# A change to a kernel

A Trainium2 kernel in raw Bass. Each change is traced through the code before it is run; then its result is given, and at the end why.

## The inputs

From the reference program:

~~~python
D_MODEL = 1024
BATCH = 1
SEQ = 256
DEPTH = 2
DEC_BATCH = 8
DEC_SEQ = 1
PAST_LEN = 1024
PAGE_SIZE = 128
HEAD_DIM = 128
ROPE_THETA = 500000.0
EPS = 1e-6
QBLK = 128
NEG = -1e30
N_EVEN = (DEPTH + 1) // 2
N_ODD = DEPTH // 2
A_HEADS = 4
A_QK_DIM = HEAD_DIM // 2
A_WIDTH = A_HEADS * HEAD_DIM
B_HEADS = 4
B_WIDTH = B_HEADS * HEAD_DIM
IDX_HEADS = 4
IDX_DIM = 64
IDX_TOPK = 256
C_HEADS = 4
C_WIDTH = C_HEADS * HEAD_DIM
CMP_BLK = 32
CMP_STRIDE = 16
CMP_HIDDEN = 256
SEL_BLK = 64
N_SEL = 16
C_WINDOW = 512
FORCE_BONUS = 1e4
D_PAIRS = ((128, 1), (512, 4), (2048, 16))
D_HEADS = 4
D_WIDTH = D_HEADS * HEAD_DIM
EVEN_SPLITS = (A_WIDTH, A_WIDTH, A_WIDTH, A_WIDTH, B_WIDTH, HEAD_DIM, HEAD_DIM, B_WIDTH, IDX_HEADS * IDX_DIM, IDX_DIM, IDX_HEADS)
E_EVEN = sum(EVEN_SPLITS)
ODD_SPLITS = (C_WIDTH, HEAD_DIM, HEAD_DIM, HEAD_DIM, HEAD_DIM, HEAD_DIM, HEAD_DIM, 3 * C_HEADS, C_WIDTH) + (D_WIDTH,) * (3 * len(D_PAIRS)) + (D_WIDTH,)
E_ODD = sum(ODD_SPLITS)
~~~

The reference program's inputs, by name, type and shape:

~~~text
x_prompt: float32 [1, 256, 1024]
x_sample: float32 [8, 1, 1024]
cache_a_k: float32 [1, 80, 128, 4, 2, 64]
cache_a_v: float32 [1, 80, 128, 4, 128]
cache_b_k: float32 [1, 80, 128, 128]
cache_b_v: float32 [1, 80, 128, 128]
cache_b_idx: float32 [1, 80, 128, 64]
cache_c_cmp_k: float32 [1, 80, 128, 128]
cache_c_cmp_v: float32 [1, 80, 128, 128]
cache_c_sel_k: float32 [1, 80, 128, 128]
cache_c_sel_v: float32 [1, 80, 128, 128]
state_c_win_k: float32 [1, 8, 512, 128]
state_c_win_v: float32 [1, 8, 512, 128]
state_d_k0: float32 [1, 8, 128, 4, 128]
state_d_v0: float32 [1, 8, 128, 4, 128]
state_d_k1: float32 [1, 8, 512, 4, 128]
state_d_v1: float32 [1, 8, 512, 4, 128]
state_d_k2: float32 [1, 8, 1024, 4, 128]
state_d_v2: float32 [1, 8, 1024, 4, 128]
page_table: int32 [8, 8]
pre_norm: float32 [2, 1024]
post_norm: float32 [2, 1024]
w_in_even: float32 [1, 1024, 3652]
w_out_even: float32 [1, 1024, 1024]
diff_lambda: float32 [1, 4, 64]
w_in_odd: float32 [1, 1024, 6924]
w_out_odd: float32 [1, 1024, 1024]
cmp_pos: float32 [1, 2, 32, 128]
cmp_w1: float32 [1, 2, 32, 128, 256]
cmp_w2: float32 [1, 2, 256, 128]
~~~

## The kernel

This version passes the check below. Parts that the changes do not touch are left out, as marked.

~~~python
import math
from contextlib import ExitStack
import numpy as np
import concourse.bass as bass
from concourse import mybir
F32 = mybir.dt.float32
I32 = mybir.dt.int32
ALU = mybir.AluOpType
ACT = mybir.ActivationFunctionType
AX = mybir.AxisListType
D = 1024
KT = D // 128
HD = 128
H = 4
NB = 8
# ... lines 16 to 25 left out
E_EVEN = 3652
# ... lines 27 to 54 left out
def constants():
# ... lines 56 to 87 left out
    put("one8", np.eye(8))
# ... lines 89 to 98 left out
EVEN_CHUNKS = [[(EVEN["qi"], 324)], [(EVEN["qa"], 512)], [(EVEN["ka"], 512)], [(EVEN["va"], 512)],
               [(EVEN["qb"], 512)], [(EVEN["kb"], 256)], [(EVEN["ga"], 512)], [(EVEN["gb"], 512)]]
def odd_chunks():
    o = ODD
    cs = [[(o["qc"], 512)], [(o["kcr"], 512)], [(o["kwin"], 268)], [(o["gc"], 512)]]
    for g in range(3):
        cs += [[(o[f"qd{g}"], 512)], [(o[f"kd{g}"], 512)]]
# ... lines 106 to 121 left out
ZE, ZO, PAIRED = columns()
def z_of(name, h):
    return ZO[name] + h // 2 * 1024 + h % 2 * 128
CHUNK_Z = ([cs[0][0] for cs in EVEN_CHUNKS],
           [ZO["qc"], ZO["kcr"], ZO["kwin"], ZO["gc"]] + [ZO[f"{k}d{g}"] for g in range(3) for k in "qk"]
           + [PAIRED + 512 * i for i in range(4)])
GATED = ({6: (0, 512), 7: (0, 512)}, {3: (0, 512), 11: (256, 256), 13: (256, 256)})
ROPED = ({0: (("qi", 5, 64, 8),), 1: (("qa", 8, 64, 8),), 2: (("ka", 8, 64, 8),), 4: (("qb", 4, 128, 16),),
# ... lines 130 to 133 left out
TILES = dict(idx=8, b=8, c=8, w=4)
# ... lines 135 to 137 left out
def shared(kind):
    return ([("own", kind)] + [("keys", kind, s) for s in range(TILES[kind] + 1)] + [("soft", kind), ("turn", kind)]
            + [("values", kind, s) for s in range(NB // PER_VALUES[kind])] + [("spread", kind)])
# ... lines 141 to 147 left out
def decode(order, steps, n):
    for _ in range(n):
        order.append(steps.pop(0))
        if steps and steps[0][0] == "soft":
            order.append(steps.pop(0))
def even_order():
    order = [("xn", 0, 0), ("xn", 0, 1), ("turn_x", 0, 0)]
    keys = [("keys", "idx", s) for s in range(TILES["idx"] + 1)]
    products = [(b, half) for b in range(NB) for half in range(2)]
    def product():
        b, half = products.pop(0)
        return [("score_a", b, half)] + ([("bcast", b + 1)] if half == 0 and 0 < b < NB - 1 else [])
# ... lines 160 to 166 stand in the diff
            7: keys[4:5] + [("index_scores",)] + keys[5:6],
            8: keys[6:7] + [("top_prompt", 4)] + product(),
            9: keys[7:8] + [("top_prompt", 4)] + product(),
            10: keys[8:9] + [("top_prompt", 4)] + product(),
            11: [("index_sum", 0), ("top_prompt", 4)] + product(),
            12: [("index_sum", 1), ("top_mask",)] + product(),
            13: [("top", 1)] + product() + [("new_a",)],
            14: [("top", 1)] + product() + [("own_a",)],
# ... lines 175 to 188 left out
    first = {16: [("combine", 7), ("output", 6)] + product(),
             17: [("query", "b"), ("probs", 7)],
# ... lines 191 to 201 left out
    values = [("a_values", b, half) for b in range(NB) for half in range(2)]
    for b in range(NB):
        order += [("cache", 1, b)] + ([("a_turn",)] if b == 2 else []) + ([("top", 1)] if b > 3 else [])
        order += [values.pop(0)] if b > 4 else []
    order += [("gelu", 0, 1)]
    steps = [("compress", 1, r) for r in BLK_ORDER]
    keys = [("keys", "b", s) for s in range(TILES["b"] + 1)]
    side = {7: [("second", 0, 0)], 8: [("second", 0, 1)], 10: [("kc_turn",)], 12: [("mixed", 0, 0), ("turn_mix", 0, 0)],
            13: [("spread", "a"), ("kept",)], 14: [("mixed", 0, 1), ("turn_mix", 0, 1), ("a_norm", 2), ("own_mask",)],
            15: [("hid_out", 1), ("mask_keys", 1), ("soft", "b")]}
    tops = [2] * 10 + [1] * 4
    for i in range(16):
        for j in (0, 1):
            order.append(steps[2 * i + j])
            if 6 <= i < 15 and j:
                order.append(keys.pop(0))
            if (i, j) == (15, 0):
                order.append(("mask_keys", 0))
        order += ([("top", tops[i])] if i < len(tops) else []) + ([values.pop(0)] if values else [])
        order += side.get(i, [])
    assert not keys
    order += [("gelu", 1, 0), ("out_rows", 0, 0, 0), ("turn", "b"), ("gelu", 1, 1), ("out_rows", 0, 0, 1)]
    order += [("values", "b", s) for s in range(4)]
    order += [("second", 1, 0), ("second", 1, 1), ("spread", "b"), ("mixed", 0, 2), ("out_rows", 0, 1, 0),
# ... lines 226 to 229 left out
def odd_order():
    dec = ([("query", "c"), ("cmp_scores",), ("cmp_turn",), ("cmp_values",), ("spread", "cmp"), ("key", "c")]
           + shared("c") + [("key", "w")] + shared("w") + [("d_scores",), ("d_turn",)]
           + [("d_values", g, s) for g in range(3) for s in range(2)] + [("d_new_values",), ("spread", "d")])
    take = {3: (1, 0), 4: (1, 0), 5: (1, 0), 6: (1, 0), 7: (1, 0), 8: (2, 1), 9: (1, 1), 10: (1, 1), 11: (1, 1),
            12: (1, 1), 13: (1, 0), 14: (1, 1), 15: (1, 1), 16: (2, 0), 17: (1, 1), 18: (1, 1), 19: (1, 1), 20: (1, 0),
            21: (1, 1), 22: (1, 0), 24: (1, 0), 25: (1, 0), 26: (1, 1), 27: (2, 2), 28: (2, 0)}
# ... lines 237 to 244 stand in the diff
    middle = {4: 0, 19: 4, 21: 7, 23: 10, 25: 13}
    order = []
    for gap in range(30):
        i, t = gap // 2, gap % 2
        if i <= LAST[1]:
            if gap == 1:
                order += [("turn_x", 1, 1), ("xn", 1, 2)]
# ... lines 252 to 269 left out
        self.full, self.free, self.view, self.banks = full, free, view, banks
        self.made = self.read = 0
    def claim(self, k=1):
        at = self.made % self.banks
        assert at + k <= self.banks
        self.made += k
        self.filling = self.view[:, at * 512:(at + k) * 512]
        return max(0, self.made - self.banks)
# ... lines 278 to 282 left out
def ap(view, *dims, at=0):
    return bass.AP(view.tensor, view.offset + at, [list(view.ap[0])] + [list(d) for d in dims])
def build(nc, ins, outs):
    ctx = ExitStack()
    with ctx:
        def sb(name, shape, dt=F32):
            return ctx.enter_context(nc.sbuf_tensor(name, shape, dt))
# ... lines 290 to 294 left out
        const = sb("const", [128, N_CONST])
        def C(name, rows=128):
            at, n = CONST[name]
            return const[0:rows, at:at + n]
        CAUSAL = [C("causal1")[:, 128:256], C("causal1")]
        DIL = [ap(C("dil1")[:, 128:129], [256, 3], [1, 128]), ap(C("dil1")[:, 0:1], [256, 3], [1, 256])]
        ring = sb("ring", [128, 6 * PART])
        Z = sb("Z", [128, 3 * E_ODD])
        XB = sb("XB", [128, 2048 + KT * 8])
        xT = XB[:, 0:2048].rearrange("p (k c) -> p k c", k=KT)
        xTs = XB[:, 2048:2048 + KT * 8].rearrange("p (k c) -> p k c", k=KT)
        X = sb("X", [128, 3, D])
        NW = sb("NW", [128, D])
# ... lines 308 to 313 stand in the diff
        KC = sb("KC", [128, 1540])
        kcT = KC[:, 0:512].rearrange("p (b c) -> p b c", b=NB)
        VC = KC[0:64, 512:1536].rearrange("p (b d) -> p b d", b=NB)
        posr = KC[0:64, 0:128]
        work = KC[0:8, 512:1537]
        SR = [flat[:, 0:1040], KC[:, 0:1040]]
        IR = flat[:, 0:1040]
# ... lines 321 to 324 left out
        SM = sb("SM", [128, 2, 768])
# ... lines 326 to 329 left out
        PT = sb("PT", [128, 768])
        GS = sb("GS", [8, 512])
        BM = sb("BM", [128, 384])
        masks = [BM[:, 0:128], BM[:, 128:384]]
        kcTp = sb("kcTp", [128, 16])
        VCp = sb("VCp", [16, HD])
        posT = sb("posT", [128, 64])
        W2 = sb("W2", [128, 2, 2, HD])
        bias1 = sb("bias1", [128, 2, 2])
        lamr = SA[:, 0:256]
        lam = sb("lam", [128, 8])
        coef = sb("coef", [64, 2])
        stat = sb("stat", [128, 80])
        small = sb("small", [128, 64])
        PN = sb("PN", [128, 3, 8])
        PNT = sb("PNT", [8, 3, 64])
        RT = sb("RT", [128, 256])
        table = sb("table", [8, NB], I32)
        tablef = sb("tablef", [8, NB])
        index = sb("index", [128, NB], I32)
        index2 = sb("index2", [128, 2, NB], I32)
        psum = ctx.enter_context(nc.psum_tensor("psum", [128, 8 * 512], F32))
        T = Ring(sem("T_full"), sem("T_free"), psum[:, 0:1024], 2)
        S = Ring(sem("S_full"), sem("S_free"), psum[:, 1024:2048], 2)
# ... lines 354 to 356 left out
        zt = {0: [Z[:, t * E_EVEN:(t + 1) * E_EVEN] for t in range(3)],
# ... lines 358 to 362 left out
        queries = [kc_rows[:, 0:512], kc_rows[:, 512:1024]]
# ... lines 364 to 368 left out
        for event in ORDER:
            if event[0] in ("score_a", "score_d"):
# ... lines 371 to 427 left out
        def rows_of(event):
            kind, a = event[0], event[1:]
            if kind == "cache":
                j = a[1] // 2
                cache = ins["cache_c_cmp_v" if a[0] else "cache_c_cmp_k"]
                return [(f"rows{a[0]}_{j}", whole(cache, range(2 * j, 2 * j + 2), 1024))]
            if kind == "keys" and a[1] < TILES[a[0]]:
# ... lines 435 to 439 left out
                cache = ins["cache_b_k" if a[0] == "b" else "cache_c_sel_k"]
# ... lines 441 to 443 left out
            if kind == "values":
                cache = ins["cache_b_v" if a[0] == "b" else "cache_c_sel_v"]
# ... lines 446 to 491 left out
        level, seen, marks, latest = {}, {}, {}, [None, 0]
# ... lines 493 to 499 left out
        def mark(name, s, value):
            marks[name] = (s, value)
# ... lines 502 to 606 left out
        for group in zip(moved("d_k2", 512) + moved("d_v2", 512), moved("d_k0", 512) + moved("d_v0", 512),
                         moved("d_k1", 512) + moved("d_v1", 512), moved("c_win_k", 128) + moved("c_win_v", 128)):
# ... lines 609 to 611 left out
        def stream(eng, name, parts):
# ... lines 613 to 616 left out
            for part in parts:
# ... lines 618 to 627 left out
                elif part[0] == "half":
                    _, cache, b, half, at, n = part
# ... lines 630 to 633 left out
                else:
                    _, cache, b, at, n = part
# ... lines 636 to 646 left out
        def _(pe):
            mm = nc.tensor.matmul
            turned, used = {}, [0]
            def tr(out, in_):
                n = in_.shape[0]
                return nc.tensor.transpose(out, in_, C("ident", n)[:, 0:n])
            def roped(name, t):
                pe.wait_ge(sem("roped"), roped_at[name, t])
# ... lines 655 to 659 left out
            def pos():
                pe.wait_ge(sem("extra_in"), 48)
                pe.wait_ge(T.free, T.claim())
                tr(T.filling[:, 0:64], posr).then_inc(T.full, 1)
# ... lines 664 to 682 left out
            def prompt_rows(t, w, n):
                pe.wait_ge(T.free, turned["x", t])
# ... lines 685 to 690 left out
            def decode_rows_of(w, n):
                pe.wait_ge(T.free, turned["x", 2])
# ... lines 693 to 713 left out
            def cache(kv, b):
# ... lines 715 to 727 left out
            def compress(kv, r):
                name = f"w1s{kv}_{r // 16}"
                if r == BLK_ORDER[0]:
                    pe.wait_ge(T.free, turned["rows", kv])
# ... lines 732 to 743 left out
                if r == CB - 1:
                    last.then_inc(sem("w1_used"), 1)
                    release(name, sem("w1_used"), kv + 1)
                    mark(("upper_done", kv), sem("w1_used"), kv + 1)
# ... lines 748 to 780 left out
            def scores(n):
                u = units[n]
                for d in u["deps"]:
                    pe.wait_ge(T.free, turned["prep", d])
                if u["kind"] == "cmp":
                    pe.wait_ge(T.free, turned["key_prompt"])
                pe.wait_ge(S.free, S.claim(u["banks"]))
# ... lines 788 to 790 left out
                last.then_inc(S.full, u["banks"])
# ... lines 792 to 810 left out
            def output(n):
                u = units[n]
                pe.wait_ge(T.free, turned["probs", n])
# ... lines 814 to 824 left out
            def index_turn():
# ... lines 826 to 841 left out
            def index_scores():
                pe.wait_ge(T.free, turned["index"])
                for t in (0, 1):
                    nk = 128 * (t + 1)
                    for j in (0, 1):
                        pe.wait_ge(S.free, S.claim())
# ... lines 848 to 852 left out
                        last.then_inc(S.full, 1)
# ... lines 854 to 858 left out
            def query(kind):
# ... lines 860 to 871 left out
            def key(kind):
# ... lines 873 to 876 left out
                tr(tp[0:HD, 0:8], zt[1][2][0:8, k:k + HD]).then_inc(T.full, 1)
                turned["key", kind] = T.made
            def own(kind):
                w = 64 if kind == "idx" else HD
                pe.wait_ge(T.free, turned["key", kind])
# ... lines 882 to 891 left out
            def keys(kind, s):
                w = 64 if kind == "idx" else HD
                if s >= 1:
# ... lines 895 to 902 left out
                    pe.wait_ge(T.free, turned["keys", kind, s - 1])
# ... lines 904 to 909 left out
                    else:
                        last.then_inc(sem("keys_used"), 1)
                        used[0] += 1
                        mark(("keys_used", kind, s - 1), sem("keys_used"), used[0])
                if s < TILES[kind]:
                    half, j, pair = s // 4, s // 2 % 2, s % 2
                    name = f"idxk{half}" if kind == "idx" else f"{kind}k{half}_{j}"
                    per = NB if kind == "idx" else 4
                    pe.wait_ge(*arrival[name])
                    slot = slot_of(name)
                    for two in range(2):
                        pe.wait_ge(T.free, T.claim())
                        tp = T.filling
                        for i in range(4):
                            c = ((4 * j + 2 * two + i // 2) % per * 4 + 2 * pair + i % 2) * w
                            last = tr(tp[0:w, i * 128:(i + 1) * 128], slot[:, c:c + w])
                        last.then_inc(T.full, 1)
                    turned["keys", kind, s] = T.made
                    if s % 4 == 3 or kind != "idx" and s % 2:
                        release(name, T.full, T.made)
            def index_sum(half):
                pe.wait_ge(sem("relu_rows"), 1)
                pe.wait_ge(O.free, O.claim())
                mm(O.filling[0:8, :], small[:, 16:24], IR[:, half * 512:(half + 1) * 512],
                   start=True, stop=True).then_inc(O.full, 1)
                if half:
                    pe.wait_ge(O.free, O.claim())
                    mm(O.filling[0:8, 0:1], small[:, 16:24], IR[:, 1024:1025], start=True, stop=True)\
                        .then_inc(O.full, 1)
            def own_mask():
                pe.wait_ge(sem("kept"), 1)
                pe.wait_ge(O.free, O.claim())
                mm(O.filling[:, 0:1], C("e128", 8), small[0:8, 50:51], start=True, stop=True).then_inc(O.full, 1)
            def mask_keys(half):
                pe.wait_ge(sem("kept"), 1)
                pe.wait_ge(O.free, O.claim())
                mm(O.filling[:, :], C("e128", 8), kept_keys[:, half * 512:(half + 1) * 512],
                   start=True, stop=True).then_inc(O.full, 1)
            def dec_new_T(rows, n):
                pe.wait_ge(T.free, T.claim())
                tp = T.filling
                for g in range(n):
                    last = tr(tp[0:8, g * rows:(g + 1) * rows], PN[0:rows, g, :])
                last.then_inc(T.full, 1)
            def turn(kind):
                sr = SR[0] if kind == "b" else SR[1]
                pe.wait_ge(sem("dec_probs"), due("pe", "dec_probs"))
                for r in range(TILES[kind]):
# ... lines 958 to 960 left out
                    last = tr(tp[:, r % 4 * 128:r % 4 * 128 + 128], sr[:, r * 128:(r + 1) * 128])
# ... lines 962 to 964 left out
            def values(kind, s):
                tiles, per = TILES[kind], PER_VALUES[kind]
                l, v, i = value_of[kind]
                if s == 0:
# ... lines 969 to 971 left out
                    mm(DB.filling[0:32, 0:HD], PNT[0:8, 0, 0:32], zt[l][2][0:8, v:v + HD], start=True, stop=False)
# ... lines 973 to 976 left out
                for b in range(per * s, per * s + per):
                    for r in range(tiles):
                        c = ((b % per) * tiles + r) * HD
                        g = 32 * (r % 4)
                        last = mm(out[g:g + 32, 0:HD], PD[:, r * 256 + b * 32:r * 256 + b * 32 + 32],
# ... lines 982 to 984 left out
                    last.then_inc(DB.full, 1)
                    release(name, DB.full, DB.made)
                else:
                    last.then_inc(sem("values_used"), 1)
                    turned["values"] = turned.get("values", 0) + 1
                    release(name, sem("values_used"), turned["values"])
            def spread(kind):
# ... lines 992 to 1002 stand in the diff
                mm(O.filling[0:64, 0:8], C("e64", 8), small[0:8, 32:40], start=True, stop=True).then_inc(O.full, 1)
            def a_scores():
                pe.wait_ge(sem("scored"), n_products)
                for half in range(2):
                    pe.wait_ge(DB.free, DB.claim())
                    for j in range(4):
                        r = half * 4 + j
                        last = tr(DB.filling[0:64, j * 128:(j + 1) * 128], SA[:, r * 64:(r + 1) * 64])
                    last.then_inc(DB.full, 1)
            def a_turn():
# ... lines 1013 to 1015 left out
                for r in range(ROWS):
                    last = tr(tp[:, r * 64:(r + 1) * 64], SRA[:, r * 128:(r + 1) * 128])
                last.then_inc(T.full, 1)
                dec_new_T(64, 1)
            def a_values(b, half):
                if b + half == 0:
                    pe.wait_ge(sem("pd_pairs"), 1)
                    pe.wait_ge(S.free, S.claim(2))
                    mm(S.filling[0:32, 0:512], PNT[0:8, 1, 0:32], zt[0][2][0:8, ZE["va"]:ZE["va"] + 512],
# ... lines 1025 to 1028 left out
                for j in range(4):
                    r, g = half * 4 + j, 32 * j
                    last = mm(S.filling[g:g + 32, 0:512], PD[:, r * 256 + b * 32:r * 256 + b * 32 + 32],
                              slot[:, j * 512:(j + 1) * 512], start=b + half == 0 and j > 0,
                              stop=b == NB - 1 and half == 1)
                if b == NB - 1 and half == 1:
                    last.then_inc(S.full, 2)
                    release(name, S.full, S.made)
# ... lines 1037 to 1039 left out
            def fold_in():
# ... lines 1041 to 1043 left out
                for j in range(4):
                    c = ZO["kcr"] if j < 2 else ZO["vcr"]
                    last = tr(tp[:, j * 128:(j + 1) * 128], zt[1][j % 2][:, c:c + 128])
                last.then_inc(T.full, 1)
                turned["fold"] = T.made
            def fold(kv, half):
                pe.wait_ge(T.free, turned["fold"])
                pe.wait_ge(O.free, O.claim())
                out = O.filling
                for r in range(16 * half, 16 * half + 16):
# ... lines 1054 to 1059 left out
                    last = mm(out[g:g + NC_P, 0:CH], ap(QK[:, 5, at:at + 1], [CS, NC_P]),
# ... lines 1061 to 1066 left out
            def hidden(kv):
# ... lines 1068 to 1070 left out
                for h in range(2):
                    last = mm(out[:, h * 16:h * 16 + NC_P], PT[:, 512 + h * 128:512 + (h + 1) * 128],
                              C("fold")[:, 0:NC_P], start=True, stop=True)
                last.then_inc(T.full, 1)
            def second_prompt(kv):
                pe.wait_ge(sem("gelu"), due("pe", "gelu"))
                pe.wait_ge(O.free, O.claim())
                for h in range(2):
                    last = mm(O.filling[0:NC_P, 0:HD], BM[:, h * 16:h * 16 + NC_P], W2[:, kv, h, :],
                              start=h == 0, stop=h == 1)
                last.then_inc(O.full, 1)
            def key_prompt():
                pe.wait_ge(sem("kcp_roped"), 1)
                pe.wait_ge(T.free, T.claim())
                tr(T.filling[:, 0:NC_P], BM[0:NC_P, 128:256]).then_inc(T.full, 1)
                turned["key_prompt"] = T.made
            def cmp_scores():
                pe.wait_ge(T.free, turned["query"])
                pe.wait_ge(DB.free, DB.claim())
                out = DB.filling
                for b in range(NB):
                    last = mm(out[0:32, 0:NC_S], QD[:, b, :], kcT[:, b, 0:NC_S], start=b == 0, stop=b == NB - 1)
                last.then_inc(DB.full, 1)
            def cmp_turn():
                pe.wait_ge(sem("dec_probs"), due("pe", "dec_probs"))
                pe.wait_ge(T.free, T.claim())
                tr(T.filling[0:NC_S, 0:32], SRC[:, 0:NC_S]).then_inc(T.full, 1)
            def cmp_values():
                pe.wait_ge(sem("imp_in"), 1)
                pe.wait_ge(O.free, O.claim())
                mm(O.filling[0:8, 0:NSEL], small[0:NC_S, 24:32], C("overlap", NC_S), start=True, stop=True)\
                    .then_inc(O.full, 1)
                pe.wait_ge(sem("dec_pd"), due("pe", "dec_pd"))
                pe.wait_ge(DB.free, DB.claim())
                out = DB.filling
                for b in range(NB):
                    g = 32 * (b % 4)
                    last = mm(out[g:g + 32, 0:HD], PD[0:NC_S, b * 32:b * 32 + 32], VC[0:NC_S, b, :],
# ... lines 1109 to 1120 stand in the diff
                mm(O.filling[0:32, 0:12], C("e32", 8), small[0:8, 32:44], start=True, stop=True).then_inc(O.full, 1)
                pe.wait_ge(sem("scored"), n_scored)
                pe.wait_ge(DB.free, DB.claim())
                for g in range(3):
                    last = tr(DB.filling[0:32, g * 128:g * 128 + DN[g]], SA[0:DN[g], g * 32:(g + 1) * 32])
                last.then_inc(DB.full, 1)
            def d_turn():
# ... lines 1128 to 1130 left out
                for g in range(3):
                    last = tr(tp[0:DN[g], g * 32:(g + 1) * 32], SR[1][0:32, g * 128:g * 128 + DN[g]])
                last.then_inc(T.full, 1)
                dec_new_T(32, 3)
            def d_values(g, j):
# ... lines 1136 to 1142 left out
                for b in range(4 * j, 4 * j + 4):
                    c = 32 * (b % 4)
                    last = mm(DB.filling[c:c + 32, :], PD[0:n, g * 256 + b * 32:g * 256 + b * 32 + 32],
# ... lines 1146 to 1149 left out
            def d_new_values():
                pe.wait_ge(P.free, copied[1, LAST[1], 2][1])
                for k in range(3):
                    v = z_of(f"vd{k}", 0)
                    last = mm(DB.filling[32 * k:32 * k + 32, :], PNT[0:8, k, 0:32],
                              ap(zt[1][2][0:8, v:v + 1], [1024, 2], [1, 256]), start=False, stop=True)
                last.then_inc(DB.full, 1)
            stages = dict(index=do_index, pos=pos, turn_x=turn_x, turn_mix=turn_mix, rows=rows, decode_rows=decode_rows,
                          out_rows=out_rows, out_decode_rows=out_decode_rows, cache=cache, compress=compress, second=second,
# ... lines 1159 to 1165 stand in the diff
                          d_scores=d_scores, d_turn=d_turn, d_values=d_values, d_new_values=d_new_values)
            for event in ORDER:
                if event[0] in stages:
                    stages[event[0]](*event[1:])
        @block.scalar
        def _(eng):
            act = nc.scalar.activation
            copy = nc.scalar.copy
            asked = []
            def t_copy(dst, src):
                copy(dst, src).then_inc(T.free, 1)
                eng.wait_ge(T.free, count(T.free))
            def t_arrive():
                eng.wait_ge(T.full, T.arrive())
                return T.reading
# ... lines 1181 to 1196 left out
            def to_xT(t):
                n = TOK[t][1]
                for half in range(2):
                    tp = t_arrive()
# ... lines 1201 to 1204 left out
                    t_copy(dst, ap(tp[:, 0:1], [128, 4], [1, n]))
# ... lines 1206 to 1213 left out
            def pos():
                tp = t_arrive()
                t_copy(posT[:, :], tp[:, 0:64])
# ... lines 1217 to 1221 left out
            def copy_z(l, i, t):
# ... lines 1223 to 1228 left out
                z, c, width = zt[l][t][0:n], CHUNK_Z[l][i], chunk_width(l, i)
# ... lines 1230 to 1242 left out
                mark(("z", l, i, t), P.free, level[P.free.name])
# ... lines 1244 to 1296 left out
            def cache(kv, b):
# ... lines 1298 to 1302 left out
            def compress(kv, r):
                if r == CB - 1:
                    eng.wait_ge(*marks["upper_done", kv])
# ... lines 1306 to 1331 left out
            def do_prep(l, k):
                p = preps[l][k]
                tp = t_arrive()
                if p["after"] is not None:
                    eng.wait_ge(*marks["qk", p["after"]])
                if (l, k) == (0, 0):
                    eng.wait_ge(*marks["index_scores"])
                w = 128 * len(p["blocks"])
                t_copy(QK[0:p["rows"], p["slot"], 0:w], tp[0:p["rows"], 0:w])
            def scores(n):
                u = units[n]
                nk = u["nk"]
                eng.wait_ge(*marks["softened", n])
# ... lines 1345 to 1352 left out
            def probs(n):
                u = units[n]
                blocks = u["pmaps"] * u["kt"]
                for i0 in range(0, blocks, 4):
                    k = min(4, blocks - i0)
                    tp = t_arrive()
                    if i0 == 0 and n:
                        eng.wait_ge(*marks["o", n - 1])
                    t_copy(PT[0:u["kw"], i0 * 128:(i0 + k) * 128], tp[0:u["kw"], 0:k * 128])
            def index_turn():
                for j in range(3):
                    tp = t_arrive()
                    w = 512 if j < 2 else 256
                    t_copy(QK[0:64, 3 + j, 0:w], tp[0:64, 0:w])
            def query(kind):
                w = 64 if kind == "idx" else HD
                tp = t_arrive()
                if asked:
                    eng.wait_ge(*marks["keys_used", asked[-1], TILES[asked[-1]] - 1])
                    eng.wait_ge(*marks["own_used", asked[-1]])
                asked.append("w" if kind == "c" else kind)
                signal = T.free if kind == "c" else sem("act_chain")
                copy(ap(QD[0:w, 0, 0:1], [36, NB], [1, H]), ap(tp[0:w, 0:1], [1, NB], [8, H])).then_inc(signal, 1)
                eng.wait_ge(signal, count(signal))
                if kind != "c":
                    t_copy(KN[0:w, :], tp[0:w, 32:40])
            def key(kind):
                tp = t_arrive()
                if kind == "w":
                    eng.wait_ge(*marks["own_used", "c"])
                t_copy(KN[:, :], tp[:, 0:8])
            def keys(kind, s):
                w = 64 if kind == "idx" else HD
                if s < TILES[kind]:
                    for two in range(2):
                        tp = t_arrive()
                        if two == 0 and s:
                            eng.wait_ge(*marks["keys_used", kind, s - 1])
                        t_copy(NW[0:w, two * 512:(two + 1) * 512], tp[0:w, :])
# ... lines 1392 to 1396 left out
            def soft(kind):
                dec_exp(128, TILES[kind] * 128 + 1, SR[0] if kind == "b" else SR[1])
            def dec_new(rows, n, s):
                tp = t_arrive()
                t_copy(PNT[:, 0:n, 0:rows], ap(tp[0:8, 0:1], [rows, n], [1, rows]))
                eng.sem_inc(sem(s), 1)
                count(sem(s))
            def turn(kind):
                eng.wait_ge(sem("pd_zero"), due("act", "pd_zero"))
                for r in range(0, TILES[kind], 4):
                    tp = t_arrive()
                    for j in (0, 1):
                        signal = T.free if j else sem("act_chain")
                        copy(ap(PD[:, r * 256 + 144 * j:r * 256 + 144 * j + 1], [256, 4], [36, 4], [1, H]),
                             ap(tp[:, 16 * j:16 * j + 1], [128, 4], [36, 4], [1, H])).then_inc(signal, 1)
                        eng.wait_ge(signal, count(signal))
                tp = t_arrive()
                for j in (0, 1):
                    signal = T.free if j else sem("act_chain")
                    copy(ap(PNT[:, 0, 16 * j:16 * j + 1], [4, 4], [1, H]), ap(tp[0:8, 16 * j:16 * j + 1], [36, 4], [1, H]))\
                        .then_inc(signal, 1)
# ... lines 1418 to 1423 stand in the diff
                    eng.wait_ge(sem("scored"), scored_at["score_a", b - 2, 1])
                t_copy(queries[b % 2], tp[:, :])
                mark(("bcast", b), T.free, level[T.free.name])
            def a_scores():
                dec_exp(64, 1025, SRA)
            def a_turn():
                tp = t_arrive()
                t_copy(SA[:, :], tp[:, :])
# ... lines 1432 to 1437 left out
            def fold_in():
                tp = t_arrive()
                eng.wait_ge(*marks["qk", kb[1]])
                t_copy(QK[:, 5, :], tp[:, :])
            def hidden(kv):
                tp = t_arrive()
# ... lines 1444 to 1450 left out
            def key_prompt():
                tp = t_arrive()
                t_copy(kcTp[:, 0:NC_P], tp[:, 0:NC_P])
            def cmp_scores():
                dec_exp(32, NC_S, SRC)
            def cmp_turn():
                tp = t_arrive()
                eng.wait_ge(sem("pd_zero"), due("act", "pd_zero"))
                copy(ap(PD[0:NC_S, 0:1], [36, NB], [1, H]), ap(tp[0:NC_S, 0:1], [4, NB], [1, H]))\
                    .then_inc(sem("act_chain"), 1)
                eng.wait_ge(sem("act_chain"), count(sem("act_chain")))
                t_copy(SA[0:NC_S, 96:128], tp[0:NC_S, 0:32])
# ... lines 1463 to 1468 left out
            def d_turn():
                tp = t_arrive()
                eng.wait_ge(sem("pd_zero"), due("act", "pd_zero"))
                for g in range(3):
                    n = DN[g]
                    signal = T.free if g == 2 else sem("act_chain")
                    copy(ap(PD[0:n, g * 256:g * 256 + 1], [36, NB], [1, H]),
                         ap(tp[0:n, g * 32:g * 32 + 1], [4, NB], [1, H])).then_inc(signal, 1)
                    eng.wait_ge(signal, count(signal))
                dec_new(32, 3, "dec_pd")
            stages = dict(xn=xn, turn_x=turn_x, turn_mix=turn_mix, pos=pos, lam=do_lam, rows=rows,
# ... lines 1480 to 1486 stand in the diff
            for event in ORDER:
                if event[0] in stages:
                    stages[event[0]](*event[1:])
        @block.vector
        def _(eng):
            V = nc.vector
            tt, ts, stt = V.tensor_tensor, V.tensor_scalar, V.scalar_tensor_tensor
# ... lines 1494 to 1551 left out
            def xn(l, t):
                r = norm(t)
                n = TOK[t][1]
                if t:
                    eng.wait_ge(*marks["xn_read", l, t - 1])
# ... lines 1557 to 1570 left out
            def do_index():
# ... lines 1572 to 1580 left out
                ts(at, O.reading[:, 0:8], float(SUB), C("sub"), mul, add).then_inc(O.free, 1)
# ... lines 1582 to 1587 left out
            def do_lam():
# ... lines 1589 to 1600 left out
                ts(coef[:, 0:1], C("mone", 64), lam[0:64, 5:6], None, mul).then_inc(step, 1)
                wait_own(step)
                tt(coef[:, 1:2], coef[:, 0:1], C("mzero", 64), add).then_inc(step, 1)
                wait_own(step)
            def after_copy(l, i, t):
# ... lines 1606 to 1623 left out
                for name, heads, stride, half in ROPED[l].get(i, ()):
                    eng.wait_ge(*marks["z", l, i, t])
# ... lines 1626 to 1628 left out
                    eng.sem_inc(sem("roped"), 1)
                    count(sem("roped"))
# ... lines 1631 to 1641 left out
            def scores(n):
                u = units[n]
                eng.wait_ge(S.full, S.arrive(u["banks"]))
                s = S.reading
                if n >= 2:
                    eng.wait_ge(*marks["p", n - 2])
# ... lines 1648 to 1671 left out
            def output(n):
# ... lines 1673 to 1677 left out
                if kind == "a":
                    V.tensor_copy(z[:, ZE["qa"] + 128 * h:ZE["qa"] + 128 * h + 128], o[:, 0:128]).then_inc(O.free, 1)
# ... lines 1680 to 1684 left out
                if kind in ("cmp", "sel", "win"):
                    j = ("cmp", "sel", "win").index(kind)
                    tt(r, r, ap(z[:, ZO["gl"] + 3 * h + j:ZO["gl"] + 3 * h + j + 1], [3, k]), mul).then_inc(step, 1)
                    wait_own(step)
                if kind == "cmp":
                    ts(r, r, C("cmpok")[:, t:t + 1], None, mul).then_inc(step, 1)
# ... lines 1691 to 1710 left out
            def index_scores():
                for t in (0, 1):
                    nk = 128 * (t + 1)
                    acc = masks[t]
                    for j in (0, 1):
                        eng.wait_ge(S.full, S.arrive())
# ... lines 1717 to 1760 left out
            def head_weights():
# ... lines 1762 to 1765 left out
                ts(small[:, 16:24], C("bm128"), small[:, 10:11], None, mul).then_inc(step, 1)
                wait_own(step)
            def keys(kind, s):
# ... lines 1769 to 1798 left out
            def mask_keys(half):
# ... lines 1800 to 1821 left out
            def soft(kind):
# ... lines 1823 to 1829 left out
            def head_rows(l, wide, bank, banks=1):
                eng.wait_ge(bank.full, bank.arrive(banks))
                src = ap(bank.reading[:, 0:1], [128 if wide else 0, H], [1, 128])
                hm = ap(C("hm32")[:, 0:1], [1, H], [0, 128])
                tt(ap(HR[l][:, 0:1], [128, H], [1, 128]), src, hm, mul).then_inc(bank.free, banks)
                wait_own(bank.free, banks)
                eng.sem_inc(sem("dec_head"), 1)
                count(sem("dec_head"))
            def values(kind, s):
                if s == NB // PER_VALUES[kind] - 1:
                    head_rows(0 if kind == "b" else 1, False, DB)
            def spread(kind):
# ... lines 1842 to 1844 left out
                if kind == "a":
                    V.tensor_copy(z[:, ZE["qa"]:ZE["qa"] + 512], o).then_inc(O.free, 1)
# ... lines 1847 to 1866 left out
            def score_a(b, half):
# ... lines 1868 to 1870 left out
                if half == 0:
                    eng.wait_ge(*marks["bcast", b])
                kv = ap(slot[:, 0:1], [512, 4], [1, 512])
                tt(kv, kv, ap(queries[b % 2][:, 0:1], [0, 4], [1, 512]), mul).then_inc(step, 1)
# ... lines 1875 to 1878 left out
            def new_a():
                zs = zt[0][2]
                for m in (0, 1):
                    tt(RT[0:8, 0:256], zs[0:8, ZE["qa"] + 256 * m:ZE["qa"] + 256 * m + 256],
                       zs[0:8, ZE["ka"] + 256 * m:ZE["ka"] + 256 * m + 256], mul).then_inc(step, 1)
                    wait_own(step)
                    signal = sem("own_a") if m else step
# ... lines 1886 to 1888 left out
            def own_a():
# ... lines 1890 to 1907 left out
            def a_turn():
                eng.wait_ge(sem("pair_in"), 1)
                tt(ap(PD[:, 0:1], [256, ROWS], [36, NB], [1, H]), ap(SA[:, 0:1], [64, ROWS], [8, NB], [2, H]),
                   ap(SA[:, 1:2], [64, ROWS], [8, NB], [2, H]), add).then_inc(step, 1)
# ... lines 1912 to 1918 left out
            def a_norm(t):
# ... lines 1920 to 1934 left out
                tt(oh, oh, ap(r[:, 0:1], [1, H], [0, 128]), mul).then_inc(step, 1)
# ... lines 1936 to 1942 left out
            def out_rows(l, c, t):
                if (c, t) == (0, 0):
                    eng.sem_inc(sem("y_free"), 1)
                    mark(("mixed", l), sem("y_free"), l + 1)
            def mix(t):
                n = TOK[t][1]
                g = zt[1][t][0:n, ZO["gc"]:ZO["gc"] + 512]
                tt(g, g, zt[1][t][0:n, ZO["qc"]:ZO["qc"] + 512], mul).then_inc(sem("mix"), 1)
# ... lines 1951 to 1978 left out
            def second_prompt(kv):
# ... lines 1980 to 1986 left out
            def score_d(g, j):
# ... lines 1988 to 1991 left out
                for b in range(4):
                    eng.wait_ge(S.full, S.arrive())
                    k = slot[0:n, b * 512:(b + 1) * 512]
                    tt(k, k, S.reading[0:n, :], mul).then_inc(S.free, 1)
                    wait_own(S.free)
# ... lines 1997 to 2012 left out
            def cmp_values():
                eng.wait_ge(O.full, O.arrive())
                imp = RT[0:8, 0:NSEL]
                tt(imp, O.reading[0:8, 0:NSEL], C("bonus", 8), add).then_inc(O.free, 1)
# ... lines 2017 to 2024 left out
            def d_scores():
                for g in range(3):
                    q, k = ZO[f"qd{g}"], ZO[f"kd{g}"]
                    tt(HR[1][0:8], zt[1][2][0:8, q:q + 512], zt[1][2][0:8, k:k + 512], mul).then_inc(step, 1)
# ... lines 2029 to 2034 left out
                tt(ap(small[0:32, 0:1], [4, 3], [1, H]), ap(O.reading[0:32, 0:1], [4, 3], [1, H]),
                   ap(C("hm32", 32)[:, 0:1], [0, 3], [1, H]), mul).then_inc(O.free, 1)
                wait_own(O.free)
                V.tensor_reduce(small[0:32, 12:15], ap(small[0:32, 0:1], [4, 3], [1, H]), AX.X, add).then_inc(step, 1)
# ... lines 2039 to 2061 left out
            stages = dict(xn=xn, norm_y=norm_y, index=do_index, lam=do_lam, rows=rows, decode_rows=decode_rows,
# ... lines 2063 to 2065 left out
                          mask_keys=mask_keys, soft=soft, values=values, spread=spread, score_a=score_a, new_a=new_a, own_a=own_a,
                          a_scores=a_scores, a_turn=a_turn, a_values=a_values, a_norm=a_norm, mixed=mixed,
                          out_rows=out_rows, mix=mix, gelu=gelu, second=second, fold=fold, hidden=hidden,
                          second_prompt=second_prompt, score_d=score_d, cmp_scores=cmp_scores, cmp_turn=cmp_turn,
# ... lines 2070 to 2074 left out
        def _(sp):
            sp.dma_start(X[:, 0, :], ins["x_prompt"][0, 0:128, :]).then_inc(sem("x_in0"), 16)
            sp.dma_start(C("ident"), ins["const"][:, 0:128]).then_inc(sem("ident_in"), 16)
# ... lines 2078 to 2087 left out
            for name, queue, parts in items:
# ... lines 2089 to 2100 left out
                if name == "wout0_1":
                    sp.wait_ge(*marks["keys_used", "b", TILES["b"] - 1])
                    load_norm(NW[:, :], "post_norm", 0, "post_in")
                    sp.wait_ge(*marks["mixed", 0])
                    load_norm(NWP, "pre_norm", 1, "pre_in")
                if name == "win1_12":
                    sp.wait_ge(sem("roped"), n_roped)
                    for out, src in OUTS[1][0:EARLY1]:
                        sp.dma_start(out, src).then_inc(sem("out0"), 16)
                if name == "wout1_1":
                    sp.wait_ge(*marks["keys_used", "w", TILES["w"] - 1])
# ... lines 2112 to 2115 left out
            for t in range(3):
                sp.wait_ge(*marks["x_done", 1, t])
# ... lines 2118 to 2161 left out
def kernel(**inputs):
# ... lines 2163 to 2166 left out
    for name in NAMES + ("const",):
        a = constants() if name == "const" else np.ascontiguousarray(inputs[name])
        arrays[f"in_{name}"] = a
        ins[name] = nc.dram_tensor(f"in_{name}", a.shape, mybir.dt.from_np(a.dtype), kind="ExternalInput").ap()
# ... lines 2171 to 2176 left out
~~~

## The check

Each version is built for the chip and then run in the instruction-level simulator with its race detector on. The run must end, and the outputs must be finite and agree with the reference within bounds. A version can fail by a data race, a semaphore race, a deadlock, NaN or inf, wrong values, a read of memory that it has not written, or a refusal by the build. The simulator fills memory that was never written with NaN and refuses most reads of bytes that still belong to an earlier tile. The race detector takes semaphore waits and drains, with what follows from them, as order. Queue order serves between TensorE's matmuls and transposes, except in the row-tile case below; on another engine it does not order a compute instruction's write after an earlier compute instruction's read, whatever the distance. It also counts as data races, when nothing orders them, two engines on one PSUM bank and 32-partition quadrant, reads included; two matmuls from different row tiles of one tiling mode into one bank and quadrant; and two Pool instructions in which different Q7 cores both read or both write the same 16 partitions, the cores being counted from each operand's start partition. A wait on an engine's compute instruction covers its earlier compute instructions. Most reads of SBUF or PSUM bytes last written under another tensor's name are refused, padding included.

## Change 1, to the kernel above

~~~diff
--- before.py
+++ after.py
@@ -160,7 +160,7 @@
     gaps = {0: [("index",), ("turn_x", 0, 1), ("xn", 0, 2)],
             1: [("turn_x", 0, 2), ("decode_rows", 0, 0), ("lam",), ("pos",)],
             2: [("cache", 0, 0), ("cache", 0, 1)],
-            3: [("query", "idx"), ("cache", 0, 2), ("cache", 0, 3)],
+            3: [("query", "idx"), ("queries_turn", "a"), ("cache", 0, 2), ("cache", 0, 3)],
             4: [("bcast", 0), ("bcast", 1), ("own", "idx"), ("cache", 0, 4), keys[0], ("cache", 0, 5)],
             5: [("head_weights",), ("cache", 0, 6), keys[1], ("cache", 0, 7)] + product(),
             6: keys[2:3] + [("index_turn",)] + keys[3:4] + product(),
@@ -237,8 +237,9 @@
     extra = {1: [("turn_x", 1, 2), ("decode_rows", 1, 0)],
              4: [("fold_in",), ("fold", 0, 0)], 5: [("fold", 0, 1)], 6: [("hidden", 0)],
              7: [("fold", 1, 0)], 8: [("second_prompt", 0), ("fold", 1, 1)], 9: [("key_prompt",), ("hidden", 1)],
-             11: [("second_prompt", 1)], 12: [("score_d", 0, 0)], 14: [("score_d", 0, 1)], 16: [("score_d", 1, 0)],
-             17: [("score_d", 1, 1)], 20: [("score_d", 2, 0)], 21: [("score_d", 2, 1)]}
+             11: [("second_prompt", 1)], 10: [("queries_turn", 0)], 12: [("score_d", 0, 0)], 14: [("score_d", 0, 1)],
+             15: [("queries_turn", 1)], 16: [("score_d", 1, 0)], 17: [("score_d", 1, 1)], 19: [("queries_turn", 2)],
+             20: [("score_d", 2, 0)], 21: [("score_d", 2, 1)]}
     starts = {5: 12, 6: 13, 7: 14, 8: 15, 9: 16, 10: 17, 11: 18, 12: 19, 13: 20, 14: 21}
     starts.update({20 + i: 22 + i for i in range(8)})
     preps = {5: (1, 2), 9: (3,), 20: (5, 6), 22: (8, 9), 24: (11, 12), 26: (14, 15)}
@@ -308,6 +309,7 @@
         PD = sb("PD", [128, 2048])
         QD = sb("QD", [128, NB, 32])
         KN = sb("KN", [128, 8])
+        QB = sb("QB", [128, H, 8])
         QK = sb("QK", [128, 6, 512])
         flat = QK[:, :, :].rearrange("p a b -> p (a b)")
         SA = sb("SA", [128, 512])
@@ -992,11 +994,24 @@
                 pe.wait_ge(sem("dec_head"), due("pe", "dec_head"))
                 pe.wait_ge(O.free, O.claim())
                 mm(O.filling[0:8, :], C("bm32"), HR[0 if kind in "ab" else 1], start=True, stop=True).then_inc(O.full, 1)
+            def queries_turn(g):
+                name = "qa" if g == "a" else f"qd{g}"
+                z, q = (zt[0][2], ZE["qa"]) if g == "a" else (zt[1][2], ZO[name])
+                roped(name, 2)
+                pe.wait_ge(T.free, T.claim())
+                for h in range(H):
+                    last = tr(T.filling[:, h * 8:h * 8 + 8], z[0:8, q + 128 * h:q + 128 * h + 128])
+                last.then_inc(T.full, 1)
+                turned["queries"], turned["group"] = T.made, g
+            def on_all_rows(bank, b):
+                pe.wait_ge(T.free, turned["queries"])
+                pe.wait_ge(bank.free, bank.claim())
+                for h in range(H):
+                    last = tr(bank.filling[:, h * 128:(h + 1) * 128], ap(QB[:, h, b:b + 1], [0, 128]))
+                last.then_inc(bank.full, 1)
+                mark(("queries_read", turned["group"]), bank.full, bank.made)
             def bcast(b):
-                roped("qa", 2)
-                pe.wait_ge(T.free, T.claim())
-                mm(T.filling[:, :], ap(C("one8", 8)[:, b:b + 1], [0, 128]), zt[0][2][0:8, ZE["qa"]:ZE["qa"] + 512],
-                   start=True, stop=True).then_inc(T.full, 1)
+                on_all_rows(T, b)
             def own_a():
                 pe.wait_ge(sem("own_a"), 1)
                 pe.wait_ge(O.free, O.claim())
@@ -1109,12 +1124,8 @@
                               start=b < 4, stop=b >= NB - 4)
                 last.then_inc(DB.full, 1)
             def score_d(g, j):
-                roped(f"qd{g}", 2)
-                q = ZO[f"qd{g}"]
                 for b in range(4 * j, 4 * j + 4):
-                    pe.wait_ge(S.free, S.claim())
-                    mm(S.filling[:, :], ap(C("one8", 8)[:, b:b + 1], [0, 128]), zt[1][2][0:8, q:q + 512],
-                       start=True, stop=True).then_inc(S.full, 1)
+                    on_all_rows(S, b)
             def d_scores():
                 pe.wait_ge(sem("own_d"), 1)
                 pe.wait_ge(O.free, O.claim())
@@ -1159,7 +1170,7 @@
                           kc_turn=kc_turn, prep=do_prep, scores=scores, probs=probs, output=output,
                           index_turn=index_turn, index_scores=index_scores, query=query, key=key, own=own,
                           head_weights=head_weights, keys=keys, index_sum=index_sum, own_mask=own_mask,
-                          mask_keys=mask_keys, turn=turn, values=values, spread=spread, bcast=bcast, own_a=own_a,
+                          mask_keys=mask_keys, turn=turn, values=values, spread=spread, queries_turn=queries_turn, bcast=bcast, own_a=own_a,
                           a_scores=a_scores, a_turn=a_turn, a_values=a_values, fold_in=fold_in, fold=fold,
                           hidden=hidden, second_prompt=second_prompt, key_prompt=key_prompt,
                           cmp_scores=cmp_scores, cmp_turn=cmp_turn, cmp_values=cmp_values, score_d=score_d,
@@ -1418,6 +1429,11 @@
                     eng.wait_ge(signal, count(signal))
                 eng.sem_inc(sem("dec_pd"), 1)
                 count(sem("dec_pd"))
+            def queries_turn(g):
+                tp = t_arrive()
+                if g != "a":
+                    eng.wait_ge(*marks["queries_read", g - 1 if g else "a"])
+                t_copy(QB[:, :, :], ap(tp[:, 0:1], [8, H], [1, 8]))
             def bcast(b):
                 tp = t_arrive()
                 if b >= 2:
@@ -1480,7 +1496,7 @@
                           decode_rows=decode_rows, out_rows=out_rows, out_decode_rows=out_decode_rows, norm_y=norm_y,
                           cache=cache,
                           compress=compress, hid_out=hid_out, gelu=gelu, kc_turn=kc_turn, prep=do_prep, scores=scores, probs=probs,
-                          index_turn=index_turn, query=query, key=key, keys=keys, soft=soft, turn=turn, bcast=bcast,
+                          index_turn=index_turn, query=query, key=key, keys=keys, soft=soft, turn=turn, queries_turn=queries_turn, bcast=bcast,
                           a_scores=a_scores, a_turn=a_turn, a_norm=a_norm, fold_in=fold_in, hidden=hidden,
                           key_prompt=key_prompt, cmp_scores=cmp_scores, cmp_turn=cmp_turn, d_scores=d_scores,
                           d_turn=d_turn)
~~~

### Trace

1. The diff, hunk by hunk.
- `even_order`: event `("queries_turn", "a")` added in gap 3, after `("query", "idx")`.
- `odd_order`: `("queries_turn", 0)`, `1` and `2` added in gaps 10, 15 and 19.
- New SBUF tensor `QB`, `[128, 4, 8]` F32, 128 bytes per partition.
- PE: new `queries_turn` (one T bank, four 8-column transposes) and helper `on_all_rows` (four 128-column transposes, one bank of T or S, and a mark). `bcast` calls it on T.
- PE `score_d`: the one-hot matmul and the `roped` wait go; it calls `on_all_rows(S, b)`.
- PE stage table: `queries_turn` added.
- ACT: new `queries_turn` copies T into `QB`, after a wait on `queries_read` unless g is "a".
- ACT stage table: `queries_turn` added.

2. Is the arithmetic the same? In `queries_turn`, `tr(T.filling[:, h * 8:h * 8 + 8], z[0:8, ...128 columns])` has n = 8, so the identity is `C("ident", 8)[:, 0:8]` and the output is [128, 8]: column 8h+b holds q[b, 128h+p] on partition p. For h = 0, 1, 3 the columns are 0–7, 8–15 and 24–31. ACT reads `ap(tp[:, 0:1], [8, H], [1, 8])`, the same 32 columns, into `QB[p, h, b]`. Then `ap(QB[:, h, b:b + 1], [0, 128])` is [128, 128] with in[p, j] = QB[p, h, b]. Its transpose gives out[j, 128h+p] = q[b, 128h+p] on every row j. That equals the one-hot product for b = 0, 3 and 7. The column start `ZO["qd{g}"]` and its contiguous 512 columns are those of the removed matmul.

3. Are operands legal and bytes written? Input and output are fp32, and the output is 4 × 128 fp32 = 2048 bytes, exactly one bank. A zero column step was already used for the stationary `one8`. Partition comes from dim 0 through `list(view.ap[0])`. All 32 values on all 128 partitions of `QB` are written by one copy under that name before any read. Every column of the T bank that ACT reads is written. PSUM's `has_written` bits: the Trainium skill's PSUM page says that several transposes packed into one bank, each with the first flag, are fine because nothing accumulates and only bits, not data, are cleared.

4. Does PE read `QB` too early? `queries_turn` sets `turned["queries"]` to T.made after its claim. ACT's `t_copy` raises `T.free` by one on completion, once per claim. `on_all_rows` waits `pe.wait_ge(T.free, turned["queries"])`. If the claim makes T.made = m, `T.free` ≥ m needs the copy into `QB` to be complete. The read is therefore ordered.

5. Can ACT overwrite `QB` while PE still reads it? The mark is rewritten by each `on_all_rows`, so the last one counts. For "a" the broadcasts are 0 and 1 in gap 4, then `product()` gives 2 to 7; the mark ends at `bcast(7)`'s T.full value. `queries_turn(0)` waits for it, and its own `t_arrive` already asks for a later T.full value. For g = 1 the wait is the S.full value of `score_d(0, 1)`'s b = 7; for g = 2, that of `score_d(1, 1)`. The Trainium skill's TensorE page states that matmuls start and complete in program order, so that increment covers the earlier transposes. The PE body is built before the ACT body, hence the marks exist when ACT looks them up.

6. Is the group named correctly? The order is turn 0 (gap 10), score 0 (12, 14), turn 1 (15), score 1 (16, 17), turn 2 (19), score 2 (20, 21). `turned["group"]` therefore matches at each mark. The dictionary `extra` lists 11 before 10, but it is looked up by gap, and no key is repeated.

7. Removed waits. `bcast` and `score_d` lose `roped(...)`. `queries_turn` holds `roped(name, 2)` before its transposes, and these are now the only PE reads of Z for this purpose. `S.free` and `T.free` waits survive in `pe.wait_ge(bank.free, bank.claim())`, evaluated once per b, so S still gets one claim and one increment of `S.full` per b. Vector's `S.arrive()` four times per `score_d` matches.

8. Could the extra T claims break the ring? T has 2 banks, and each turn shifts parity by one. `assert at + k <= self.banks` only matters for k = 2. The printed T claims are all single and ACT's `t_arrive` takes one; the two-bank claims printed are on S, whose count does not move. PE and ACT both walk ORDER, so the new claim and arrival meet at the same place.

9. Could the earlier `roped` wait hang? In gap 3, `queries_turn("a")` needs `qa` for token group 2, from chunk 1. If `decode_rows(0, 1)` were placed after gap 3's list, PE would block before issuing it. The placing loop is left out. Gap 1 names `("turn_x", 0, 2), ("decode_rows", 0, 0)` explicitly, and odd gap 1 does likewise; that special case is needed if the general decode rows go before a gap's list, since chunk 0 must wait for its turn. Under that reading chunk 1 is issued in gap 3 before the turn. For the odd layer, `qd0` is chunk 4 (gaps 8, 9), `qd1` chunk 6 (12, 13) and `qd2` chunk 8 (16, 17); the turns come in gaps 10, 15 and 19, later in either reading. Some doubt stays on gap 3 alone.

10. Could ACT's new wait on `S.full` form a cycle? At gap 15 ACT waits for PE to finish gap 14's `score_d(0, 1)`. PE needs S banks freed by Vector's `tt(k, k, S.reading...)`, in the same or earlier events. Nothing printed there needs an ACT event later than gap 15. All `S.full` increments printed come from PE, in order, so no other increment can satisfy the wait early.

11. Do later writers of Z collide with the moved reads? Vector's `spread("a")` overwrites `qa` after an `O.full` wait on a later PE matmul, which covers the earlier transposes. Reading Z only once per group narrows the reading window.

12. Space grows by 128 bytes per partition; ring sizes are left out, so no total can be formed.

13. Weighing: no certain fault appears in the printed lines. The riskiest new access is the reuse of `QB` across groups, closed by `eng.wait_ge(*marks["queries_read", g - 1 if g else "a"])`. The remaining doubt is a deadlock at gap 3 if the hidden loop places decode rows late; the explicit `decode_rows` in gap 1 speaks against it. The version is expected to pass.

Verdict before the run: it passes the check (chance of passing: 83 in 100).

### Result

The version passed the check. It also gave the right result on a Trainium2 chip.

## Why change 1 passed

A near version deadlocked:

~~~text
DeadlockException: Deadlock detected!
simulate(): machine quiescent with 26 timeline(s) still parked — deadlock:
  core 0 I-2516: parked on SemWait { wait: SyncWait { sync_type: semaphore, id: 101, ant_name: Some("T_free"), wait_mode: sem_ge_imm, wait_value: Some(147), wait_reg: None }, receive_overhead_ns: 29 }
  core 0 I-5012: parked on SemWait { wait: SyncWait { sync_type: semaphore, id: 102, ant_name: Some("S_full"), wait_mode: sem_ge_imm, wait_value: Some(62), wait_reg: None }, receive_overhead_ns: 8 }
[cut]
~~~

From that version to this one:

~~~diff
--- before.py
+++ after.py
@@ -1003,5 +1003,5 @@
                     last = tr(T.filling[:, h * 8:h * 8 + 8], z[0:8, q + 128 * h:q + 128 * h + 128])
                 last.then_inc(T.full, 1)
-                turned["queries"] = T.made
+                turned["queries"], turned["group"] = T.made, g
             def on_all_rows(bank, b):
                 pe.wait_ge(T.free, turned["queries"])
@@ -1010,5 +1010,5 @@
                     last = tr(bank.filling[:, h * 128:(h + 1) * 128], ap(QB[:, h, b:b + 1], [0, 128]))
                 last.then_inc(bank.full, 1)
-                mark("queries_read", bank.full, bank.made)
+                mark(("queries_read", turned["group"]), bank.full, bank.made)
             def bcast(b):
                 on_all_rows(T, b)
@@ -1433,5 +1433,5 @@
                 tp = t_arrive()
                 if g != "a":
-                    eng.wait_ge(*marks["queries_read"])
+                    eng.wait_ge(*marks["queries_read", g - 1 if g else "a"])
                 t_copy(QB[:, :, :], ap(tp[:, 0:1], [8, H], [1, 8]))
             def bcast(b):
~~~

The place most easily broken is ACT's reuse of `QB`: `queries_turn(0)`, `queries_turn(1)` and `queries_turn(2)` overwrite it, and each must wait for the previous group's last transposes and for nothing that needs its own copy first.

The rule comes from the code. The PE body is built whole before the ACT body, and `mark` does `marks[name] = (s, value)`, so one name keeps only its last value. In the passing version `mark(("queries_read", turned["group"]), bank.full, bank.made)` gives each group its own name, and `marks["queries_read", g - 1 if g else "a"]` fetches the earlier group's value. For g = 0 that is `bcast(7)`'s `T.full` value.

The near version used the single name `"queries_read"`. By the time ACT was built it held the `S.full` value of `score_d(2, 1)` at b = 7. ACT at `queries_turn(0)` would then wait for transposes that need its own copies first.

The message fits: one instruction is parked on `S_full` at 62, likely ACT in that wait, and another on `T_free` at 147, likely PE waiting for ACT to free T. The message names no engine, and the list is cut. Whether the PE line is the `turned["queries"]` wait or a `T.claim()` cannot be told from it.

The trace in hindsight. Step 5 decided it, with step 6: it found the last rewrite of the mark within each group, the values for "a", 0 and 1, and that "the PE body is built before the ACT body". It did not say that this build order makes the group key necessary for the wait on the mark, which is what the near version shows.

Step 9 rested on a guess about the left-out placing loop, and step 10 on printed lines alone, with part of Vector's `score_d` left out. Step 11's `O.full` wait for `spread("a")` is also in left-out lines. The pass settles the gap 3 deadlock doubt and the cycle question for this order. The chip run gave the right result as well.

To carry over. Where one engine's body is built after another's and looks up recorded semaphore values by name, check that a buffer reused several times has a separate name per use; otherwise an early wait gets the last use's value and can deadlock.
